# A change to a kernel

A Trainium2 kernel in raw Bass. Each change is traced through the code before it is run; then its result is given, and at the end why.

## The inputs

From the reference program:

~~~python
D_MODEL = 1024
BATCH = 1
SEQ = 256
DEPTH = 2
DEC_BATCH = 8
DEC_SEQ = 4
PAST_LEN = 2048
PAGE_SIZE = 128
N_META = 16
POOL_WINDOWS = (2, 4, 8, 16)
N_POOL_GROUPS = len(POOL_WINDOWS)
POOL_GROUP = D_MODEL // N_POOL_GROUPS
POOL_CTX = max(POOL_WINDOWS) - 1
CONV_WIDTH = 31
CONV_CTX = CONV_WIDTH - 1
D_FF = ((8 * D_MODEL // 3 + 255) // 256) * 256
N_EXPERTS = 8
TOP_K = 2
N_POOL_LAYERS = (DEPTH + 1) // 2
N_CONV_LAYERS = DEPTH // 2
DEEPNORM_ALPHA = float((2 * DEPTH) ** 0.25)
DEEPNORM_BETA = float((8 * DEPTH) ** -0.25)
LN_EPS = 1e-5
kernel_name = "hybrid_pool_conformer_deepnorm_moe_step"
_drawn_inputs = setup_inputs
def setup_inputs(seed: int = 0) -> dict:
    key = jax.random.key(seed)
    ks = jax.random.split(key, 32)
    n = lambda k, shape, s: jax.random.normal(k, shape, jnp.float32) * s
    D, F, E = D_MODEL, D_FF, N_EXPERTS
    NP, NC = N_POOL_LAYERS, N_CONV_LAYERS
    return {
        "x_prompt": n(ks[0], (BATCH, SEQ, D), 1.0),
        "x_sample": n(ks[1], (DEC_BATCH, DEC_SEQ, D), 1.0),
        "state_pool": n(ks[2], (NP, DEC_BATCH, POOL_CTX, D), 1.0),
        "state_conv": n(ks[3], (NC, DEC_BATCH, CONV_CTX, D), 0.5),
        "meta": n(ks[4], (N_META, D), 1.0),
        "pool_w": n(ks[5], (NP, N_POOL_GROUPS, POOL_GROUP, POOL_GROUP), DEEPNORM_BETA * POOL_GROUP ** -0.5),
        "pool_scale": 1.0 + n(ks[6], (NP, D), 0.1),
        "conv_w1": n(ks[7], (NC, D, 2 * D), D ** -0.5),
        "conv_b1": n(ks[8], (NC, 2 * D), 0.02),
        "conv_dw": n(ks[9], (NC, CONV_WIDTH, D), CONV_WIDTH ** -0.5),
        "conv_dw_b": n(ks[10], (NC, D), 0.02),
        "conv_ln_g": 1.0 + n(ks[11], (NC, D), 0.05),
        "conv_ln_b": n(ks[12], (NC, D), 0.02),
        "conv_w2": n(ks[13], (NC, D, D), DEEPNORM_BETA * D ** -0.5),
        "conv_b2": n(ks[14], (NC, D), 0.02),
        "ln_mix_g": 1.0 + n(ks[15], (DEPTH, D), 0.05),
        "ln_mix_b": n(ks[16], (DEPTH, D), 0.02),
        "ln_ffn_g": 1.0 + n(ks[17], (DEPTH, D), 0.05),
        "ln_ffn_b": n(ks[18], (DEPTH, D), 0.02),
        "ffn_w_gate": n(ks[19], (NP, D, F), D ** -0.5),
        "ffn_w_up": n(ks[20], (NP, D, F), D ** -0.5),
        "ffn_w_down": n(ks[21], (NP, F, D), DEEPNORM_BETA * F ** -0.5),
        "moe_router": n(ks[22], (NC, D, E), D ** -0.5),
        "moe_w_gate": n(ks[23], (NC, E, D, F), D ** -0.5),
        "moe_w_up": n(ks[24], (NC, E, D, F), D ** -0.5),
        "moe_w_down": n(ks[25], (NC, E, F, D), DEEPNORM_BETA * F ** -0.5),
    }
def setup_inputs(seed=0):
    import zlib
    import numpy as np
    out = dict(_drawn_inputs(seed))
    spreads = {}
    factors = {'conv_b1': 2.691,
     'conv_dw_b': 3.008,
     'conv_ln_g': 2.682,
     'conv_ln_b': 10.099,
     'conv_b2': 4.054}
    for name, (base, spread) in spreads.items():
        noise = np.random.default_rng([zlib.crc32(name.encode()), seed]).standard_normal(out[name].shape)
        drawn = base * np.exp(spread * noise) if base else spread * noise
        out[name] = __import__('jax').numpy.asarray(drawn.astype(out[name].dtype))
    for name, factor in factors.items():
        out[name] = (out[name] * factor).astype(out[name].dtype)
    return out
~~~

## The kernel

This version passes the check below. Parts that the changes do not touch are left out, as marked.

~~~python
from contextlib import ExitStack
import concourse.bass as bass
from concourse import mybir
F32 = mybir.dt.float32
F32R = mybir.dt.float32r
I32 = mybir.dt.int32
U32 = mybir.dt.uint32
ALU = mybir.AluOpType
ACT = mybir.ActivationFunctionType
AX = mybir.AxisListType
P = 128
RAW = 11
# ... lines 13 to 16 left out
def build_trunk(nc, x_prompt, x_sample, state_pool, state_conv, meta, pool_w, pool_scale, conv_w1,
# ... lines 18 to 21 left out
    D = x_prompt.shape[2]
    KC = D // P
    SEQ = x_prompt.shape[1]
    SB, ST_ = x_sample.shape[:2]
# ... lines 26 to 29 left out
    F = ffn_w_gate.shape[2]
    E = moe_router.shape[2]
    NPR = META + SEQ
    NS = SB * ST_
    NT = NPR + NS
    NM = SEQ + NS
    ALPHA = float(4) ** 0.25
    HALF = D // 2
    TW = 256
    TR = 2
    NJ = F // TW
    FC = F // P
    IN_ROWS = (P, P, NT - 2 * P)
    OUT_ROWS = (P, P, NM - 2 * P)
# ... lines 44 to 50 left out
    NB = NJ // 2 + 1
    BW = 2 * TW
# ... lines 53 to 65 left out
    with ExitStack() as ctx:
# ... lines 67 to 73 left out
        def const(name, shape, dt=F32):
            n = 4
            for s in shape[1:]:
                n *= s
            t = at(name, shape, dt, place[0])
            place[0] += (n + 31) // 32 * 32
            return t
# ... lines 81 to 83 left out
        ident = const("ident", [P, P])
        mean_mat = const("mean_mat", [P, P])
        ones = const("ones", [P, P])
        before = const("before", [P, P])
        slot_no = const("slot_no", [P, P])
        vec = const("vec", [P, 104 + KC * TAPS])
        eps = const("eps", [P, 1])
        router = const("router", [P, KC, E])
        logits = const("logits", [P, 3, E])
        top_v = const("top_v", [P, 3, 8])
        top_i = const("top_i", [P, 3, 8], U32)
        top_f = const("top_f", [P, 3, 2])
        prob = const("prob", [P, 3, 4])
# ... lines 97 to 106 stand in the diff
        std3 = const("std3", [P, 5])
        work = place[0]
        end = 229368
        def area(name, shape, dt, offset):
            n = 4
            for s in shape[1:]:
                n *= s
            assert work + offset + n <= end, (name, work + offset + n - end)
            return at(name, shape, dt, work + offset)
        XB = KC * NT * 4
        zT = area("zT", [P, KC, NT], F32, 0)
        x_hi = area("x_hi", [P, KC, NT], F32R, XB)
        x_lo = area("x_lo", [P, KC, NT], F32R, 2 * XB)
        A3 = 3 * XB
        PEXT = PCTX + NPR + SB * (PCTX + ST_)
        pext = area("pext", [P, KC, PEXT], F32, A3)
        dT = area("dT", [P, KC, NT], F32, A3 + KC * PEXT * 4)
# ... lines 124 to 140 left out
        uext = area("uext", [P, KC, UEXT], F32, A3)
        A4 = A3 + KC * UEXT * 4
        cacc = area("cacc", [P, KC, NM], F32, A4)
        unat = area("unat", [32, 2, D], F32, XB)
# ... lines 145 to 147 left out
        uc_hi = area("uc_hi", [P, NPE, UW], F32R, A4 + KC * NM * 4)
        uc_lo = area("uc_lo", [P, NPE, UW], F32R, A4 + KC * NM * 4 + NPE * UW * 4)
        sconv = at("sconv", [P, 2, D], F32, slot(4))
        prod = at("prod", [P, KC * SB * CCTX], F32, slot(4))
        st_t = at("st_t", [P, KC, CCTX * SB], F32, slot(5))
        cs = at("cs", [P, KC, NS], F32, slot(10))
        dw_lo = at("dw_lo", [P, TAPS, NPE], F32, slot(10) + 1024)
        dw_hi = at("dw_hi", [P, TAPS, NPE], F32R, slot(10) + 1536)
        diag_at = [(slot(8), slot(9)), (slot(6), slot(7)), (slot(4), slot(5))]
        diag_h = [at(f"diag_h{i}", [P, 2048], F32R, hi_at) for i, (hi_at, lo_at) in enumerate(diag_at)]
# ... lines 158 to 164 stand in the diff
        g_row = area("g_row", [P, D], F32, M0 + 4096)
        b_row = area("b_row", [P, D], F32, M0 + 8192)
        y_rows = area("y_rows", [P, D], F32, M0 + 12288)
# ... lines 168 to 173 stand in the diff
        ht_lo = area("ht_lo", [P, 2 * TR, P], F32R, M1 + 14336)
        yy = area("yy", [P, D], F32, 0)
        xg_rows = area("xg_rows", [P, D], F32, 4096)
        row_in = area("row_in", [P, E], U32, 8192)
        row_out = area("row_out", [P, E], U32, 8224)
        row_ys = area("row_ys", [P, 1], U32, 8256)
        row_f = area("row_f", [P, E], F32, 8288)
# ... lines 181 to 187 stand in the diff
        def sem(name):
            return ctx.enter_context(nc.semaphore(name))
        raw_landed = [sem(f"raw_landed{i}") for i in range(RAW)]
# ... lines 191 to 202 left out
        consts_ready = sem("consts_ready")
# ... lines 204 to 209 left out
        pool_step = sem("pool_step")
# ... lines 211 to 218 left out
        var_done = sem("var_done")
# ... lines 220 to 249 left out
        placed = sem("placed")
# ... lines 251 to 253 left out
        sel_ready = sem("sel_ready")
# ... lines 255 to 258 left out
        sums_loaded = sem("sums_loaded")
        rows_found = sem("rows_found")
        in_ready = sem("in_ready")
# ... lines 262 to 268 left out
        rows_ready = sem("rows_ready")
        last_stats = sem("last_stats")
# ... lines 271 to 276 stand in the diff
        xg_lo_done = sem("xg_lo_done")
        h_turned = sem("h_turned")
# ... lines 279 to 322 left out
        A_IN = 5
        A_CONV = A_IN + len(CONV_JOBS)
# ... lines 325 to 331 stand in the diff
        U_BANKS = (6, 7, 0, 1)
        Z_BEFORE = (0, KC, 2 * KC, 2 * KC)
# ... lines 334 to 346 left out
        def _(sp):
# ... lines 348 to 351 left out
            def load_vectors():
                rows = [(pool_scale[0:1], 1), (conv_b1[0:1], 2), (conv_dw_b[0:1], 1), (conv_ln_g[0:1], 1),
# ... lines 354 to 364 left out
            sp.dma_start(xin[META:P, 0, :], x_prompt[0, 0:P - META, :]).then_inc(x_landed[0], 16)
            sp.dma_start(xin[:, 1, :], x_prompt[0, P - META:2 * P - META, :]).then_inc(x_landed[1], 16)
            sp.dma_start(xin[META:META + NS, 2, :], x_sample.rearrange("b t d -> (b t) d")).then_inc(x_landed[2], 16)
# ... lines 368 to 384 left out
            def expert_tile(e, j):
                b = max(k for k in range(NB) if FIRST[k] <= j)
                at_tile = j - FIRST[b]
                if at_tile < 2 * halves(b):
                    w = (moe_w_gate, moe_w_up)[at_tile // halves(b)]
                    if b == NB - 1:
                        r0, rows, view = 0, D, wide
                    else:
                        r0, rows, view = at_tile % 2 * HALF, HALF, quad
                    cols = slice(b * BW, min((b + 1) * BW, F))
# ... lines 395 to 403 left out
            sp.dma_start(new_pool_prompt[0, 0], x_prompt[0, SEQ - PCTX:SEQ, :]).then_inc(stored, 16)
# ... lines 405 to 417 left out
            def load_sums():
                for i in range(3):
                    n = OUT_ROWS[i]
                    sp.dma_start(acc[0:n, i, :], sums_dram[P * i:P * i + n, :]).then_inc(sums_loaded, 16)
            def store_y(k):
                for i in range(3):
# ... lines 424 to 426 left out
                    else:
                        sp.dma_start(y_sample.rearrange("b t d -> (b t) d"), acc[0:NS, i, :]).then_inc(y_stored, 16)
# ... lines 429 to 478 left out
        def _(pool):
            pool.memset(ident[:], 0.0).then_inc(pool_step, 1)
            pool.wait_ge(pool_step, 1)
            pool.affine_select(out=ident[:], in_=ident[:], compare_op=ALU.not_equal, fill=1.0, base=0,
                               pattern=[[-1, P]], channel_multiplier=1).then_inc(consts_ready, 1)
            pool.memset(mean_mat[:], 1.0 / D).then_inc(consts_ready, 1)
            pool.memset(pext[:, :, 0:PCTX], 0.0).then_inc(ctx_zeroed, 1)
            pool.memset(eps[:], LN_EPS).then_inc(consts_ready, 1)
            pool.iota(slot_no[:], pattern=[[1, P]], base=0, channel_multiplier=0,
                      allow_small_or_imprecise_dtypes=True).then_inc(consts_ready, 1)
            pool.memset(ones[:], 1.0).then_inc(consts_ready, 1)
            pool.memset(before[:], 1.0).then_inc(pool_step, 1)
            pool.wait_ge(pool_step, 2)
            pool.affine_select(out=before[:], in_=before[:], compare_op=ALU.is_ge, fill=0.0, base=-1,
# ... lines 493 to 506 stand in the diff
            rows = bass.IndirectOffsetOnAxis
            def fetch(n, e):
                pool.indirect_dma_start(xg_rows[:], None, rows_dram, rows(row_in[:, e:e + 1], 0)).then_inc(xg_landed, 16)
            def add(n, e):
# ... lines 511 to 520 stand in the diff
                if e == 2:
                    pool.wait_ge(sums_stored, 64)
                    pool.wait_ge(out_ready, 1)
                elif e > 2:
                    pool.wait_ge(added, 16 * (e - 2))
                if e > 1:
                    add(e - 2, e - 2)
            pool.wait_ge(added, 16 * (E - 2))
            add(E - 2, E - 2)
            pool.wait_ge(added, 16 * (E - 1))
            pool.wait_ge(rows_stored, 48)
            pool.indirect_dma_start(z_rows[:], None, sums_dram, rows(row_out[:, E - 1:E], 0)).then_inc(z_landed, 16)
# ... lines 533 to 536 left out
            pool.indirect_dma_start(y_prompt[0], rows(row_out[:, E - 1:E], 0), y_rows[:], None,
                                    bounds_check=SEQ - 1, oob_is_err=False).then_inc(y_placed, 16)
            pool.indirect_dma_start(y_sample.rearrange("b t d -> (b t) d"), rows(row_ys[:], 0), y_rows[:], None,
                                    bounds_check=NS - 1, oob_is_err=False).then_inc(y_placed, 16)
# ... lines 541 to 547 stand in the diff
                        fetch(r * E + e, e)
                        if e:
                            pool.wait_ge(added, r * (16 * E) + 16 * (e - 1))
                            add(r * E + (e - 1), e - 1)
# ... lines 552 to 558 stand in the diff
            act.dma_start(xin[0:META, 2, :], x_prompt[0, 2 * P - META:SEQ, :]).then_inc(x_landed[2], 16)
            act.dma_start(spool[0:SB * PCTX, :], state_pool[0].rearrange("b j d -> (b j) d")).then_inc(spool_landed, 16)
            def hi(t, n=None):
# ... lines 562 to 571 left out
            for job, (i, half) in enumerate(IN_JOBS):
# ... lines 573 to 601 left out
            def norm(L, following, tile=None):
# ... lines 603 to 609 left out
                act.wait_ge(var_done, L + 1)
# ... lines 611 to 639 left out
            def diagonals(j, first, end):
                q, k0, k1 = DIAGS[j]
                n = k1 - k0
                for m in range(first, min(end, 2 * n)):
                    k, cols = k0 + m % n, slice(m % n * P, (m % n + 1) * P)
# ... lines 645 to 731 left out
            for k, (i, half) in enumerate(X_JOBS):
                n = OUT_ROWS[i]
                act.wait_ge(turned, T_XJ + k + 1)
                cols = slice(half * HALF, (half + 1) * HALF)
                act.copy(xn[0:n, i, cols], ps[(3 + k) % 8][0:n, :]).then_inc(rows_copied, 1)
            act.wait_ge(gap_ready, 1)
            act.activation(prob[:, :, 1:2], prob[:, :, 0:1], ACT.Exp).then_inc(exp_done, 1)
# ... lines 739 to 753 left out
            def one_expert(r, first, side, last):
# ... lines 755 to 757 left out
                kept = last and isinstance(r, int)
# ... lines 759 to 762 left out
                def silu(j):
                    w = halves(j) * TW
                    act.wait_ge(tile_used, t0 + (T_MOE + gate_end(j) + 1))
                    act.wait_ge(h_done, n * NB + (FC + j))
                    act.activation(sgn[:, 0:w], ps[(j + 1) % 2][:, 0:w], ACT.Silu).then_inc(silu_done, 1)
                def turn_evac(j):
                    k = halves(j) * TR
                    act.wait_ge(h_turned, n * NB + (j + 1))
# ... lines 771 to 803 left out
                for k in range(2):
                    act.activation(yy[:, k * HALF:(k + 1) * HALF], ps[6 + k][:, :], ACT.Copy,
                                   scale=share[:, bass.ds(first + side, 1)]).then_inc(yy_done, 1)
# ... lines 807 to 831 left out
        def _(pe):
            pe.wait_ge(consts_ready, N_CONSTS)
# ... lines 834 to 847 left out
            def keep_busy(count, bank=7):
                for _ in range(count):
                    pe.matmul(ps[bank][:, 0:P], mean_mat[:], mean_mat[:], start=True, stop=True)
# ... lines 851 to 885 left out
            def norm(L):
# ... lines 887 to 904 left out
                last.then_inc(var_done, 1)
                keep_busy(KEEP_BUSY, 3 if L == 0 else 7)
            def feature_block(banks, n, t, blocks, x_base=None):
                wh, wl = wide(w_hi[t % HIGH]), wide(w_lo[raw_slot(t)])
                for c in range(KC):
                    if x_base is not None:
                        pe.wait_ge(xlo_done, x_base + c + 1)
                    for bank, s in zip(banks, blocks):
                        cols = slice(s * P, (s + 1) * P)
# ... lines 914 to 933 left out
            for i in range(NJ):
# ... lines 935 to 938 left out
                for s in range(TR):
                    for c in range(KC):
                        cols = slice(c * P, (c + 1) * P)
# ... lines 942 to 968 left out
            for j, (q, k0, k1) in enumerate(DIAGS):
# ... lines 970 to 983 left out
                for k in range(k0, k1):
                    cols = slice((k - k0) * P, (k - k0 + 1) * P)
# ... lines 986 to 1007 left out
            for k, (i, half) in enumerate(X_JOBS):
# ... lines 1009 to 1015 left out
                n = OUT_ROWS[i]
# ... lines 1017 to 1021 left out
            keep_busy(4, bank=1)
            pe.wait_ge(mask_ready, 1)
            for i in range(3):
                for k in range(i + 1):
                    n = OUT_ROWS[k]
                    last = pe.matmul(ps[1][:, i * E:(i + 1) * E], (before if k == i else ones)[0:n, :], taken[0:n, k, :],
                              start=(k == 0), stop=(k == i))
            last.then_inc(placed, 1)
            for k in range(3):
                n = OUT_ROWS[k]
                last = pe.matmul(ps[2][:, 0:E], ones[0:n, :], taken[0:n, k, :], start=(k == 0), stop=(k == 2))
# ... lines 1033 to 1043 stand in the diff
                pe.wait_ge(xg_landed, 16 * g + 16)
                for half in range(2):
                    for c in range(4):
# ... lines 1047 to 1049 left out
            def one_expert(r, first, side, last):
# ... lines 1051 to 1053 left out
                def rows_block(bank, j, g):
# ... lines 1055 to 1068 left out
                def turn_h(j):
                    pe.wait_ge(h_done, n * NB + (FC + j + 1))
                    if j >= 2:
                        pe.wait_ge(ht_lo_done, n * NB + (j - 1))
# ... lines 1073 to 1075 left out
                def down(j, g):
                    pe.wait_ge(ht_lo_done, n * NB + (j + 1))
                    for i in range(halves(j)):
# ... lines 1079 to 1084 left out
                        for s, half in steps:
                            cols = slice(half * HALF, (half + 1) * HALF)
# ... lines 1087 to 1093 left out
                for j in range(NB):
# ... lines 1095 to 1098 left out
                    pe.wait_ge(silu_done, n * NB + (FC + max(0, j - 1)))
# ... lines 1100 to 1102 left out
                    pe.wait_ge(h_done, n * NB + (FC + max(0, j - 1)))
# ... lines 1104 to 1108 left out
                turn_h(NB - 1)
                if not last:
                    gather_turn(n + 1)
                down(NB - 1, TE - 1)
            def one_pass(r):
# ... lines 1114 to 1117 left out
                else:
                    with pe.Fori(0, E // 2 - 1) as d:
                        for side in range(2):
# ... lines 1121 to 1130 stand in the diff
            with pe.If(largest > P):
                with pe.Fori(1, 3) as r:
                    for k in range(len(FINDS)):
# ... lines 1134 to 1137 left out
        def _(dve):
# ... lines 1139 to 1143 left out
            def lo(t, n=None):
                dve.wait_ge(hi_ready, t + 1 if n is None else n * TE + (t + 1))
                dve.tensor_tensor(w_lo[raw_slot(t)][:], raw[raw_slot(t)][:], w_hi[t % HIGH][:],
                                  ALU.subtract).then_inc(split_ready, 1)
            for job, (i, half) in enumerate(IN_JOBS):
# ... lines 1149 to 1152 left out
                elif half == 0 and i == 2:
                    dve.wait_ge(turned, job + 1)
                    dve.tensor_copy(pext[:, 0:4, PCTX + 2 * P:PCTX + NPR], src[:, :, 0:META])
                    for c in range(4):
                        last = dve.tensor_copy(pext_s[:, c, :, PCTX:PCTX + ST_],
                                               src[:, c, META:META + NS].rearrange("p (b j) -> p b j", b=SB))
# ... lines 1159 to 1164 stand in the diff
                    dve.wait_ge(pooled, c + 1)
                    dve.scalar_tensor_tensor(out=zT[:, c, :], in0=ps[c][:, 0:NT], scalar=v(V_SCALE + c),
                                             in1=zT[:, c, :], op0=ALU.mult, op1=ALU.add).then_inc(z_done, 1)
            dve.wait_ge(evac_v, 3)
            dve.wait_ge(ctx_zeroed, 1)
            for g, w in enumerate(WINDOWS):
# ... lines 1171 to 1201 left out
            def norm(L):
# ... lines 1203 to 1210 left out
                for c in range(KC):
                    dve.tensor_tensor(z(c), z(c), ps[0][:, 0:n], ALU.subtract).then_inc(xc_done, 1)
# ... lines 1213 to 1226 left out
                for c in range(KC):
                    dve.scalar_tensor_tensor(out=z(c), in0=z(c), scalar=v(g + c), in1=rs[:, 0:n],
                                             op0=ALU.mult, op1=ALU.mult).then_inc(yg_done, 1)
# ... lines 1230 to 1235 left out
            dve.scalar_tensor_tensor(out=vec[:, V_B2:V_B2 + KC], in0=vec[:, V_FB:V_FB + KC], scalar=ALPHA,
                                     in1=vec[:, V_B2:V_B2 + KC], op0=ALU.mult, op1=ALU.add).then_inc(gains_ready, 1)
            norm(0)
            def state_products(t):
                m = CCTX - t
                first = st_t[:, 0, t * SB:t * SB + 1]
                rows = bass.AP(tensor=first.tensor, offset=first.offset,
# ... lines 1243 to 1251 left out
            for i in range(NJ):
                lo(2 * i + 2)
                lo(2 * i + 3)
                if i == 0:
                    dve.wait_ge(turned, T_CONVJ)
                    link(dve.tensor_copy(dw_hi[:], dw_cols[:, :, Q0:KC]))
                    dve.tensor_tensor(dw_lo[:], dw_cols[:, :, Q0:KC], dw_hi[:], ALU.subtract).then_inc(dw_lo_ready, 1)
# ... lines 1259 to 1271 left out
                for s in range(2):
                    q = 2 * i + s
                    dve.wait_ge(silu_done, q + 1)
                    dve.tensor_tensor(h[:, q, :], sg[s][:], ps[2 * (q % 4) + 1][:, 0:NT], ALU.mult).then_inc(h_done, 1)
            for i in range(-1, NJ):
                if 0 <= i < NJ - 1:
                    lo(T_DOWN + i + 2)
                if i + 1 < NJ:
# ... lines 1280 to 1283 left out
                    dve.tensor_tensor(h_lo[k][:], h[:, 2 * i + 2:2 * i + 4, :], h_hi[k][:],
                                      ALU.subtract).then_inc(jlo_done, 1)
            for c in range(KC):
# ... lines 1287 to 1291 left out
                dve.tensor_tensor(zT[:, c, :], zT[:, c, :], ps[c][:, 0:NT], ALU.add).then_inc(z_done, 1)
# ... lines 1293 to 1314 left out
            def sample_tap(c, d):
# ... lines 1316 to 1322 left out
                dve.scalar_tensor_tensor(out=out, in0=uext_s[:, c, :, 0:ST_ - d], scalar=v(V_DW + KC * k + c),
                                         in1=held, op0=ALU.mult, op1=ALU.add).then_inc(conv_step, 1)
                convolved.append(KC + c)
            def uc_low(c):
                dve.wait_ge(uc_hi_done, c + 1)
                dve.tensor_tensor(uc_lo[:, c, :], uext[:, Q0 + c, META:META + UW], uc_hi[:, c, :],
                                  ALU.subtract).then_inc(uc_lo_done, 1)
            for i in range(NW1 // 2):
# ... lines 1331 to 1340 left out
                for s in range(2):
# ... lines 1342 to 1346 left out
                    dve.scalar_tensor_tensor(out=uext_s[:, q, :, :],
                                             in0=src[:, NPR:NT].rearrange("p (b j) -> p b j", b=SB), scalar=v(V_B1 + q),
                                             in1=sg[s][:, NPR:NT].rearrange("p (b j) -> p b j", b=SB),
                                             op0=ALU.add, op1=ALU.mult).then_inc(u_done, 1)
# ... lines 1351 to 1367 left out
            dve.tensor_tensor(cacc[:, SHARED, 0:SEQ], cacc[:, SHARED, 0:SEQ], ps[2 + SHARED - Q0][:, 0:SEQ],
                              ALU.add).then_inc(rows_convolved, 1)
# ... lines 1370 to 1373 left out
            for i in range(NW2):
                lo(T_W2 + 2 + i)
                dve.wait_ge(tile_used, T_W2 + i + 1)
                for s in range(2):
                    q = 2 * i + s
                    dve.wait_ge(scaled, KC + q + 1)
                    dve.tensor_tensor(zT[:, q, META:NT], zT[:, q, META:NT], ps[q][:, 0:NM], ALU.add).then_inc(z_done, 1)
# ... lines 1381 to 1395 left out
            dve.tensor_tensor(prob[:, :, 0:1], top_v[:, :, 1:2], top_v[:, :, 0:1], ALU.subtract).then_inc(gap_ready, 1)
            link(dve.tensor_copy(top_f[:], top_i[:, :, 0:2]))
            for i in range(3):
                for k, pick in enumerate((pick1, pick2)):
                    last = dve.tensor_scalar(pick[:, i, :], slot_no[:, 0:E], top_f[:, i, k:k + 1], None, ALU.is_equal)
            link(last)
            for i in range(3):
                n = OUT_ROWS[i]
                last = dve.tensor_tensor(taken[0:n, i, :], pick1[0:n, i, :], pick2[0:n, i, :], ALU.add)
            last.then_inc(mask_ready, 1)
            dve.wait_ge(exp_done, 1)
# ... lines 1407 to 1424 stand in the diff
                shape = [P, e1 - e0, 3, P]
                dve.tensor_tensor(sel[:, e0:e1, :, :], slot_no[:].unsqueeze(1).unsqueeze(1).to_broadcast(shape),
                                  slot_of[:, :, e0:e1].rearrange("p i e -> p e i").unsqueeze(3).to_broadcast(shape),
# ... lines 1428 to 1457 stand in the diff
                dve.tensor_copy(row_out[:], row_f[:]).then_inc(out_ready, 1)
            output_rows(0)
            def rows_stats(k, i):
                n = OUT_ROWS[i]
                for half in range(2):
                    dve.bn_stats(stats[0:n, i, half, :],
                                 acc[0:n, i, half * HALF:(half + 1) * HALF]).then_inc(fin_half, 1)
                dve.wait_ge(fin_half, 6 * k + 2 * i + 2)
                dve.bn_aggr(mv[0:n, i, :], stats[0:n, i, :, :].rearrange("p a b -> p (a b)")).then_inc(fin_stats, 1)
            def rows_center(k, i):
                n = OUT_ROWS[i]
                dve.wait_ge(fin_stats, 3 * k + i + 1)
                dve.scalar_tensor_tensor(out=acc[0:n, i, :], in0=acc[0:n, i, :], scalar=mv[0:n, i, 0:1],
                                         in1=g_row[0:n, :], op0=ALU.subtract, op1=ALU.mult).then_inc(fin_g, 1)
            def rows_scale(k, i):
                n = OUT_ROWS[i]
                dve.wait_ge(fin_std, 3 * k + i + 1)
                dve.reciprocal(std3[0:n, i:i + 1], std3[0:n, i:i + 1]).then_inc(fin_recip, 1)
                dve.wait_ge(fin_g, 3 * k + i + 1)
                dve.wait_ge(fin_recip, 3 * k + i + 1)
                dve.scalar_tensor_tensor(out=acc[0:n, i, :], in0=acc[0:n, i, :], scalar=std3[0:n, i:i + 1],
                                         in1=b_row[0:n, :], op0=ALU.mult, op1=ALU.add).then_inc(fin_out, 1)
            def xg_low(g):
                for k in range(2):
                    dve.wait_ge(xg_hi_done, 2 * g + (k + 1))
                    dve.tensor_tensor(xg_lo[:, 4 * k:4 * k + 4, :],
                                      ps[1 + 2 * k][:, :].rearrange("p (c n) -> p c n", c=4),
                                      xg_hi[:, 4 * k:4 * k + 4, :], ALU.subtract).then_inc(xg_lo_done, 1)
            def one_expert(r, first, side, last):
# ... lines 1487 to 1489 left out
                kept = last and isinstance(r, int)
# ... lines 1491 to 1493 left out
                def mult(j):
                    w = halves(j) * TW
                    dve.wait_ge(silu_done, n * NB + (FC + j + 1))
                    dve.wait_ge(tile_used, n * TE + (T_MOE + up_end(j) + 1))
                    dve.tensor_tensor(hn[:, 0:w], sgn[:, 0:w], ps[2 + (j + 1) % 2][:, 0:w], ALU.mult).then_inc(h_done, 1)
                def turn_low(j):
                    k = halves(j) * TR
                    dve.wait_ge(ht_hi_done, n * NB + (j + 1))
                    dve.tensor_tensor(ht_lo[:, 0:k, :], ps[4 + j % 2][:, 0:k * P].rearrange("p (c n) -> p c n", c=k),
                                      ht_hi[:, 0:k, :], ALU.subtract).then_inc(ht_lo_done, 1)
                for j in range(NB):
                    a = FIRST[j] + AHEAD
# ... lines 1506 to 1511 stand in the diff
                        ahead(a + 2)
# ... lines 1513 to 1521 stand in the diff
                        ahead(a + 5)
# ... lines 1523 to 1539 stand in the diff
                ahead(TE + AHEAD - 1)
            def last_rows():
                dve.wait_ge(z_landed, 16)
                for k in range(2):
                    cols = slice(k * HALF, (k + 1) * HALF)
# ... lines 1545 to 1548 left out
                    dve.scalar_tensor_tensor(out=yy[:, cols], in0=ps[6 + k][:, :], scalar=share[:, E - 1:E],
                                             in1=z_rows[:, cols], op0=ALU.mult, op1=ALU.add).then_inc(yy_done, 1)
                    dve.wait_ge(yy_done, 2 * E - 1 + k)
                    dve.bn_stats(stats[:, 3, k, :], yy[:, cols]).then_inc(last_step, 1)
# ... lines 1553 to 1555 left out
                dve.scalar_tensor_tensor(out=y_rows[:], in0=yy[:], scalar=mv[:, 3, 0:1], in1=g_row[:],
                                         op0=ALU.subtract, op1=ALU.mult).then_inc(last_step, 1)
# ... lines 1558 to 1560 left out
                dve.scalar_tensor_tensor(out=y_rows[:], in0=y_rows[:], scalar=std3[:, 3:4], in1=b_row[:],
                                         op0=ALU.mult, op1=ALU.add).then_inc(rows_ready, 1)
            def sample_rows():
                link(dve.tensor_scalar(small[:, 0:1], row_f[:, E - 1:E], float(SEQ), None, ALU.is_lt))
                link(dve.tensor_scalar(small[:, 0:1], small[:, 0:1], 65536.0, float(SEQ), ALU.mult, ALU.subtract))
                link(dve.tensor_tensor(row_ys[:], row_f[:, E - 1:E], small[:, 0:1], ALU.add))
            def one_pass(r):
# ... lines 1568 to 1574 left out
                else:
                    with dve.Fori(0, E // 2 - 1) as d:
                        for side in range(2):
                            one_expert(r, 2 * d, side, False)
# ... lines 1579 to 1584 stand in the diff
            largest = dve.value_load(most_i[0:1, 0:1], min_val=0, max_val=NM)
            with dve.If(largest > P):
                dve.wait_ge(y_placed, 32)
                with dve.Fori(1, 3) as r:
                    dve.wait_ge(gathered, r * (2 * E))
                    dve.wait_ge(added, r * (16 * E))
                    dve.tensor_scalar(slot_of[:, :, 0:E], slot_of[:, :, 0:E], float(P), None,
                                      ALU.subtract).then_inc(slots_moved, 1)
# ... lines 1593 to 1601 stand in the diff
                    xg_low(r * E)
                    one_pass(r)
                dve.wait_ge(sums_loaded, 96)
                for i in range(3):
                    rows_stats(1, i)
                for i in range(3):
                    rows_center(1, i)
                for i in range(3):
                    rows_scale(1, i)
_INS = ['x_prompt', 'x_sample', 'state_pool', 'state_conv', 'meta', 'pool_w', 'pool_scale', 'conv_w1', 'conv_b1',
# ... lines 1612 to 1632 left out
~~~

## The check

Each version is built for the chip and then run in the instruction-level simulator with its race detector on. The run must end, and the outputs must be finite and agree with the reference within bounds. A version can fail by a data race, a semaphore race, a deadlock, NaN or inf, wrong values, a read of memory that it has not written, or a refusal by the build. The simulator fills memory that was never written with NaN and refuses most reads of bytes that still belong to an earlier tile.

## Change 1, to the kernel above

~~~diff
--- before.py
+++ after.py
@@ -97,10 +97,11 @@
         pick1 = const("pick1", [P, 3, E])
         pick2 = const("pick2", [P, 3, E])
         taken = const("taken", [P, 3, E])
-        GC = E + 2
-        gate = const("gate", [P, 3, GC])
+        GC = 2 * E + 2
+        row_cols = const("row_cols", [P, 3, GC], F32R)
+        any_row = const("any_row", [P, 1], U32)
         slot_of = const("slot_of", [P, 3, E + 1])
-        trash = const("trash", [P, 2])
+        trash = const("trash", [P, 5])
         most = const("most", [P, 1])
         most_i = const("most_i", [P, 1], I32)
         mv = const("mv", [P, 4, 2])
@@ -158,7 +159,7 @@
         diag_l = [at(f"diag_l{i}", [P, 2048], F32R, lo_at) for i, (hi_at, lo_at) in enumerate(diag_at)]
         M0 = XB
         xn = area("xn", [P, 3, D], F32, M0)
-        sel = area("sel", [P, E, 3, P], F32, M0 + 12288)
+        sel = area("sel", [P, E, 3, P], F32R, M0 + 12288)
         acc = area("acc", [P, 3, D], F32, M0 + 24576)
         logits_t = area("logits_t", [E, NM], F32, M0 + 24576)
         z_rows = area("z_rows", [P, D], F32, M0)
@@ -168,6 +169,7 @@
         M1 = M0 + 36864
         xg_hi = area("xg_hi", [P, KC, P], F32R, M1)
         xg_lo = area("xg_lo", [P, KC, P], F32R, M1 + 4096)
+        hn_all = area("hn_all", [P, D], F32, M1 + 8192)
         hn = area("hn", [P, BW], F32, M1 + 8192)
         sgn = area("sgn", [P, BW], F32, M1 + 10240)
         ht_hi = area("ht_hi", [P, 2 * TR, P], F32R, M1 + 12288)
@@ -181,7 +183,9 @@
         share = area("share", [P, E], F32, 8320)
         small = area("small", [P, 8], F32, 8352)
         stats = area("stats", [P, 4, 2, 6], F32, 8384)
-        found = area("found", [P, 1 + E * (GC + 1)], F32, 8576)
+        gate = area("gate", [P, 3, E], F32, 9280)
+        found = area("found", [P, 1 + E + E * (GC + 1)], F32, 8576)
+        assert 8576 + 4 * (1 + E + E * (GC + 1)) <= 9280
         rows_dram = nc.dram_tensor("rows_dram", (NM, D), F32, kind="Internal").ap()
         sums_dram = nc.dram_tensor("sums_dram", (NM + P, D), F32, kind="Internal").ap()
         ps = [ctx.enter_context(nc.psum_tensor(f"bank{i}", [P, 512], F32)) for i in range(8)]
@@ -271,6 +275,9 @@
         last_std = sem("last_std")
         first_half = sem("first_half")
         rows_moved = sem("rows_moved")
+        warmed = sem("warmed")
+        first_found = sem("first_found")
+        gate_step = sem("gate_step")
         found_moved = sem("found_moved")
         last_step = sem("last_step")
         xg_hi_done = sem("xg_hi_done")
@@ -325,7 +332,7 @@
         A_U = A_CONV + len(U_JOBS)
         AHEAD = 5
         EARLY_TILES = 3
-        FINDS = ((0, 1, 4), (1, 4, 5), (4, E, 6))
+        FINDS = ((0, E // 2, 5), (E // 2, E, 6))
         MEAN_LAG = 2
         KEEP_BUSY = 12
         MEAN_AHEAD = 4
@@ -493,14 +500,15 @@
                                pattern=[[1, P]], channel_multiplier=-1).then_inc(consts_ready, 1)
             for t in (logits, taken, slot_of):
                 pool.memset(t[:], 0.0 if t is not slot_of else NEG).then_inc(consts_ready, 1)
-            pool.memset(gate[:], 0.0).then_inc(pool_step, 1)
+            pool.iota(any_row[:], pattern=[[1, 1]], base=0, channel_multiplier=1).then_inc(consts_ready, 1)
+            pool.memset(row_cols[:].bitcast(F32), 0.0).then_inc(pool_step, 1)
             pool.iota(trash[:, 0:1], pattern=[[1, 1]], base=NM, channel_multiplier=1,
                       allow_small_or_imprecise_dtypes=True).then_inc(consts_ready, 1)
             pool.iota(trash[:, 1:2], pattern=[[1, 1]], base=-NM, channel_multiplier=-1,
                       allow_small_or_imprecise_dtypes=True).then_inc(consts_ready, 1)
             pool.wait_ge(pool_step, 3)
-            pool.memset(gate[:, :, 0:1], 1.0).then_inc(consts_ready, 1)
-            pool.iota(gate[:, :, GC - 1:GC], pattern=[[P, 3], [1, 1]], base=0, channel_multiplier=1,
+            pool.memset(row_cols[:, :, 0:1].bitcast(F32), 1.0).then_inc(consts_ready, 1)
+            pool.iota(trash[:, 2:5], pattern=[[P, 3]], base=0, channel_multiplier=1,
                       allow_small_or_imprecise_dtypes=True).then_inc(consts_ready, 1)
             pool.wait_ge(var_done, 2)
             pool.memset(uext[:, :, 0:CCTX], 0.0).then_inc(ctx_zeroed, 1)
@@ -511,10 +519,12 @@
                 pool.wait_ge(yy_done, 2 * n + 2)
                 pool.indirect_dma_start(sums_dram, rows(row_out[:, e:e + 1], 0), yy[:], None,
                                         compute_op=ALU.add).then_inc(added, 16)
+            pool.wait_ge(var_done, 4)
+            pool.indirect_dma_start(hn_all[:], None, x_prompt[0], rows(any_row[:], 0)).then_inc(warmed, 16)
             pool.wait_ge(rows_stored, 48)
             pool.wait_ge(in_ready, 1)
             fetch(0, 0)
-            pool.wait_ge(in_ready, 3)
+            pool.wait_ge(in_ready, 2)
             for e in range(1, E):
                 pool.wait_ge(gathered, 2 * e)
                 fetch(e, e)
@@ -541,7 +551,7 @@
             with pool.If(largest > P):
                 pool.indirect_dma_start(sums_dram, rows(row_out[:, E - 1:E], 0), yy[:], None).then_inc(added, 16)
                 for r in (1, 2):
-                    pool.wait_ge(in_ready, r * 3 + 3)
+                    pool.wait_ge(in_ready, r * 2 + 2)
                     pool.wait_ge(out_ready, r + 1)
                     for e in range(E):
                         pool.wait_ge(gathered, r * (2 * E) + 2 * e)
@@ -552,7 +562,7 @@
                     pool.wait_ge(added, r * (16 * E) + 16 * (E - 1))
                     add(r * E + (E - 1), E - 1)
                     pool.wait_ge(added, r * (16 * E) + 16 * E)
-        N_CONSTS = 13
+        N_CONSTS = 14
         @block.scalar
         def _(act):
             act.dma_start(xin[0:META, 0, :], meta).then_inc(x_landed[0], 16)
@@ -1033,11 +1043,11 @@
             last.then_inc(counted, 1)
             def find_rows(r, k):
                 e0, e1, bank = FINDS[k]
-                pe.wait_ge(sel_ready, r * len(FINDS) + (k + 1))
+                pe.wait_ge(sel_ready, r * len(FINDS) + (k + 2))
                 for e in range(e0, e1):
                     for i in range(3):
                         n = OUT_ROWS[i]
-                        last = pe.matmul(ps[bank][:, GC * e:GC * (e + 1)], sel[0:n, e, i, :], gate[0:n, i, :],
+                        last = pe.matmul(ps[bank][:, GC * e:GC * (e + 1)], sel[0:n, e, i, :], row_cols[0:n, i, :],
                                          start=(i == 0), stop=(i == 2))
                 last.then_inc(rows_found, 1)
             def gather_turn(g):
@@ -1121,10 +1131,17 @@
                             one_expert(r, 2 * d, side, False)
                     for side in range(2):
                         one_expert(r, E - 2, side, side == 1)
+            pe.wait_ge(sel_ready, 1)
+            for i in range(3):
+                n = OUT_ROWS[i]
+                last = pe.matmul(ps[1][:, 0:2], sel[0:n, 0, i, :], row_cols[0:n, i, GC - 2:GC],
+                                 start=(i == 0), stop=(i == 2))
+            last.then_inc(first_found, 1)
             for k in range(len(FINDS)):
                 pe.wait_ge(acc_ready, FINDS[k][2] - 2)
                 find_rows(0, k)
-            keep_busy(8, bank=1)
+            pe.wait_ge(in_ready, 1)
+            keep_busy(4, bank=1)
             one_pass(0)
             pe.wait_ge(flag_ready, 1)
             largest = pe.value_load(most_i[0:1, 0:1], min_val=0, max_val=NM)
@@ -1159,6 +1176,7 @@
                     last.then_inc(evac_v, 1)
             dve.wait_ge(consts_ready, N_CONSTS)
             link(dve.tensor_scalar(recip[:], slot_no[:, 0:16], 1.0, None, ALU.add))
+            dve.tensor_copy(row_cols[:, :, GC - 1], trash[:, 2:5])
             link(dve.reciprocal(recip[:], recip[:]))
             def residual(chunks):
                 for c in chunks:
@@ -1407,18 +1425,13 @@
             link(dve.tensor_scalar(prob[:, :, 2:3], prob[:, :, 1:2], 1.0, None, ALU.add))
             link(dve.reciprocal(prob[:, :, 2:3], prob[:, :, 2:3]))
             link(dve.tensor_tensor(prob[:, :, 3:4], prob[:, :, 1:2], prob[:, :, 2:3], ALU.mult))
-            dve.wait_ge(placed, 1)
             for i in range(3):
                 last = dve.tensor_scalar(pick1[:, i, :], pick1[:, i, :], prob[:, i, 2:3], None, ALU.mult)
             link(last)
+            dve.wait_ge(placed, 1)
             for i in range(3):
                 last = dve.scalar_tensor_tensor(out=slot_of[:, i, 0:E], in0=ps[1][:, i * E:(i + 1) * E], scalar=1.0,
                                                 in1=taken[:, i, :], op0=ALU.add, op1=ALU.mult)
-            for i in range(3):
-                n = OUT_ROWS[i]
-                last = dve.scalar_tensor_tensor(out=gate[0:n, i, 1:1 + E], in0=pick2[0:n, i, :],
-                                                scalar=prob[0:n, i, 3:4], in1=pick1[0:n, i, :],
-                                                op0=ALU.mult, op1=ALU.add)
             link(last)
             link(dve.tensor_scalar(slot_of[:, :, 0:E], slot_of[:, :, 0:E], 1.0, None, ALU.subtract))
             def select(e0, e1):
@@ -1428,30 +1441,41 @@
                                   ALU.is_equal).then_inc(sel_ready, 1)
             found_at = found[:, 0:GC * E].rearrange("p (e c) -> p e c", c=GC)
             found_row = found_at[:, :, GC - 1]
-            def input_rows(k):
-                e0, e1, bank = FINDS[k]
-                cols = slice(GC * e0, GC * e1)
-                dve.tensor_copy(row_in[:, e0:e1], ps[bank][:, cols].rearrange("p (e c) -> p e c", c=GC)[:, :, GC - 1])\
-                    .then_inc(in_ready, 1)
-                dve.tensor_copy(found[:, cols], ps[bank][:, cols]).then_inc(found_moved, 1)
+            def found_share(c):
+                return found[:, c:c + E * (GC + 1)].rearrange("p (e c) -> p e c", c=GC + 1)[:, :, 0]
             select(0, 1)
-            select(1, 4)
             dve.wait_ge(turned, T_XJ + len(X_JOBS))
-            dve.wait_ge(rows_found, 1)
-            input_rows(0)
-            select(4, E)
+            for i in range(3):
+                n = OUT_ROWS[i]
+                last = dve.scalar_tensor_tensor(out=gate[0:n, i, :], in0=pick2[0:n, i, :], scalar=prob[0:n, i, 3:4],
+                                                in1=pick1[0:n, i, :], op0=ALU.mult, op1=ALU.add)
+            last.then_inc(gate_step, 1)
+            dve.wait_ge(first_found, 1)
+            dve.tensor_copy(row_in[:, 0:1], ps[1][:, 1:2]).then_inc(in_ready, 1)
+            dve.wait_ge(gate_step, 1)
+            dve.tensor_copy(row_cols[:, 0:2, 1:1 + E], gate[:, 0:2, :])
+            dve.tensor_copy(row_cols[0:NS, 2, 1:1 + E], gate[0:NS, 2, :]).then_inc(gate_step, 1)
+            dve.wait_ge(gate_step, 2)
+            dve.tensor_tensor(row_cols[:, 0:2, 1 + E:1 + 2 * E], gate[:, 0:2, :], row_cols[:, 0:2, 1:1 + E], ALU.subtract)
+            dve.tensor_tensor(row_cols[0:NS, 2, 1 + E:1 + 2 * E], gate[0:NS, 2, :], row_cols[0:NS, 2, 1:1 + E],
+                              ALU.subtract).then_inc(gate_step, 1)
+            dve.wait_ge(gate_step, 3)
+            select(1, E // 2)
+            select(E // 2, E)
             dve.wait_ge(counted, 1)
             link(dve.tensor_reduce(most[:], ps[2][:, 0:E], AX.X, ALU.max))
             dve.tensor_copy(most_i[:], most[:]).then_inc(flag_ready, 1)
-            for k in (1, 2):
-                dve.wait_ge(rows_found, k + 1)
-                input_rows(k)
+            dve.wait_ge(rows_found, 1)
+            dve.tensor_copy(found[:, 0:GC * (E // 2)], ps[5][:, 0:GC * (E // 2)]).then_inc(found_moved, 1)
+            dve.wait_ge(rows_found, 2)
+            dve.tensor_copy(found[:, GC * (E // 2):GC * E], ps[6][:, GC * (E // 2):GC * E]).then_inc(found_moved, 1)
+            dve.wait_ge(found_moved, 2)
+            dve.tensor_copy(row_in[:, 1:E], found_row[:, 1:E]).then_inc(in_ready, 1)
             def output_rows(r):
                 dve.wait_ge(found_moved, r * len(FINDS) + len(FINDS))
                 dve.tensor_scalar(row_f[:], found_at[:, :, 0], trash[:, 1:2], trash[:, 0:1], ALU.mult,
                                   ALU.add).then_inc(rows_moved, 1)
-                dve.tensor_copy(share[:], found[:, 1:].rearrange("p (e c) -> p e c", c=GC + 1)[:, :, 0])\
-                    .then_inc(rows_moved, 1)
+                dve.tensor_tensor(share[:], found_share(1), found_share(1 + E), ALU.add).then_inc(rows_moved, 1)
                 dve.wait_ge(rows_moved, r * 3 + 2)
                 dve.tensor_tensor(row_f[:], row_f[:], found_row, ALU.add).then_inc(rows_moved, 1)
                 dve.wait_ge(rows_moved, r * 3 + 3)
@@ -1506,6 +1530,9 @@
                     ahead(a)
                     if halves(j) == 2:
                         ahead(a + 1)
+                    if kept and j == NB - 2:
+                        dve.wait_ge(sums_loaded, 48)
+                        rows_stats(0, 0)
                     if j:
                         turn_low(j - 1)
                     if halves(j) == 2:
@@ -1513,9 +1540,10 @@
                         ahead(a + 3)
                     else:
                         ahead(a + 1)
+                    if kept and j == NB - 2:
+                        rows_stats(0, 1)
                     if kept and j == NB - 1:
-                        for i in range(2):
-                            rows_center(0, i)
+                        rows_center(0, 2)
                     mult(j)
                     if 0 < j < NB - 1:
                         ahead(a + 4)
@@ -1523,17 +1551,14 @@
                     elif j:
                         ahead(a + 2)
                     if kept and j == NB - 2:
-                        dve.wait_ge(sums_loaded, 48)
-                        for i in range(3):
-                            rows_stats(0, i)
+                        rows_stats(0, 2)
                         dve.wait_ge(rows_landed, 32)
+                        for i in range(2):
+                            rows_center(0, i)
                 if kept:
-                    rows_center(0, 2)
-                    for i in range(2):
+                    for i in range(3):
                         rows_scale(0, i)
                 turn_low(NB - 1)
-                if kept:
-                    rows_scale(0, 2)
                 if not last:
                     xg_low(n + 1)
                 ahead(TE + AHEAD - 2)
@@ -1579,6 +1604,7 @@
                     for side in range(2):
                         one_expert(r, E - 2, side, side == 1)
             xg_low(0)
+            dve.wait_ge(warmed, 16)
             one_pass(0)
             last_rows()
             dve.wait_ge(flag_ready, 1)
@@ -1593,9 +1619,11 @@
                     dve.wait_ge(slots_moved, r)
                     for e0, e1, bank in FINDS:
                         select(e0, e1)
-                    for k in range(len(FINDS)):
+                    for k, (e0, e1, bank) in enumerate(FINDS):
                         dve.wait_ge(rows_found, r * len(FINDS) + (k + 1))
-                        input_rows(k)
+                        dve.tensor_copy(found[:, GC * e0:GC * e1], ps[bank][:, GC * e0:GC * e1]).then_inc(found_moved, 1)
+                    dve.wait_ge(found_moved, r * len(FINDS) + len(FINDS))
+                    dve.tensor_copy(row_in[:], found_row).then_inc(in_ready, 2)
                     output_rows(r)
                     for j in range(EARLY_TILES):
                         lo(T_MOE + j, r * E)
~~~

### Trace

1. The diff, in its order:
 - Constants: `GC` 10 to 18; `row_cols` [P,3,18] F32R replaces const `gate`; new `any_row`; `trash` has 5 columns.
 - Areas: `sel` becomes F32R; `hn_all` is at M1+8192; `gate` moves to area 9280; `found` grows.
 - Semaphores and tables: `warmed`, `first_found`, `gate_step`; `FINDS` has two entries, banks 5 and 6.
 - Pool: iota of `any_row`, memsets through bitcast, iota into `trash[:, 2:5]`, a warm-up indirect DMA into `hn_all`, new `in_ready` thresholds; `N_CONSTS` is 14.
 - PE: `find_rows` waits k+2; a small matmul goes to `ps[1][:, 0:2]`; `keep_busy` shrinks behind `in_ready`.
 - DVE: index copy to `row_cols`, hi/lo gate split, early `row_in[:, 0:1]`, merged row copies, two-term `share`, reordered final statistics, `wait_ge(warmed, 16)`, and changed later rounds.

2. Constants. `any_row` adds one increment to `consts_ready`. The memset of column 0 keeps one, and the moved index iota keeps one. Thus 13 becomes 14. `pool_step` reaches 3 through the `row_cols` memset, and Pool waits for 3 before rewriting column 0. DVE copies `trash[:, 2:5]` into column 17 after 14 increments, so both producers precede it. Constant space grows by 224-128+32 = 128 bytes, since `trash` stays in 32; the total has left-out terms.

3. Area space. `found` has 1+8+8*19 = 161 words, 644 bytes, ending at 9220, below 9280. `gate` takes 96 bytes and ends at 9376. XB is 8*304*4 = 9728, so `gate` lies over `zT`. Are X-job transposes still reading `zT`? DVE writes `gate` only after `dve.wait_ge(turned, T_XJ + len(X_JOBS))`, which closes that.

4. Select counts. Round 0 runs select(0,1), select(1,4), select(4,8), giving 3. `find_rows(0,0)` waits 2 and `(0,1)` waits 3. Round 1 adds 4 and 5; its waits are 2+2 and 2+3. Round 2 adds 6 and 7 and waits for 6 and 7. Counts agree. The last block ends at column 144 of 512.

5. Bank 1. Can the small matmul overwrite ranks that DVE is reading? It waits `sel_ready` 1; DVE issues select(0,1) after linking the `slot_of` operations that read `ps[1]`. `keep_busy(4, bank=1)` waits `in_ready` 1, attached to the DVE read of `ps[1][:, 1:2]`. Both directions are ordered. Banks 5 and 6 keep `acc_ready` thresholds 3 and 4.

6. Columns. The small matmul reads columns 16 and 17. Column 17 holds the index, column 16 initial zero. DVE later writes column 16 as expert 7's low gate, but first waits `first_found` 1. That read/write pair is closed. Gate rows are full for i = 0,1 and 0:32 for i = 2; the copies use exactly those extents, and the matmul uses n=32 there.

7. Values. Index 287 needs nine mantissa bits, and selection entries are 0 or 1. Gate is split as hi plus residual. `found_share(1)` reads word 1+19e = 18e+(1+e), the hi entry; `found_share(9)` reads 18e+(9+e), the low entry. Expert 7 gives words 134 and 142, inside 161. Empty slots get zeros, and the `trash` expression supplies their output row.

8. Input rows. Round 0 makes two increments of `in_ready`; Pool waits 1 for fetch 0 and 2 for later fetches. Round 1 adds 2 to make 4, matching r*2+2; round 2 makes 6. `found_moved` rises by two per round. The single increment by 2 on a compute instruction deserves suspicion: the Trainium skill's overview lists compute increments as 1. No printed builder check settles a refusal, so this remains a lesser risk. The bitcast memsets feeding an F32R matmul are also unsettled by the Trainium skill.

9. Final statistics. `rows_stats` still runs in order 0,1,2 and increments `fin_half` 2,4,6, matching 2*i+2. The first follows `sums_loaded` 48. Centers 0 and 1 follow `rows_landed` 32; center 2 comes later in DVE order, and scales follow all centers. Numeric waits remain in sequence.

10. Warm-up area, earlier owners. Region `hn_all` is XB+45056 to XB+49152. A3 is XB+19456, so this is A3+25600 to A3+29696. `uext` ends at A3+8*334*4 = A3+10688, while `cacc` ends at A3+19904 and `uc_hi` begins there, with `uc_lo` behind it up to A3+29056. Pool waits `var_done` 4. The convolution and its own normalization precede the w2 result and that fourth variance, so the named earlier owners are past. Left-out scratch areas cannot be judged.

11. Warm-up area, later owners. `hn` spans M1+8192 to M1+10240 and `sgn` spans M1+10240 to M1+12288. The DMA's 4096 bytes cover both. DVE runs `dve.wait_ge(warmed, 16)` before its first `mult`, protecting its writes to `hn`. What protects `sgn`, which ACT writes?

12. ACT's first write is `act.activation(sgn[:, 0:w], ps[(j + 1) % 2]..., ACT.Silu)`. With n=0,j=0 it waits `h_done` FC+0, already met by the dense FFN, and `tile_used` through the gate tiles. Group 0 has gate tiles 0 and 1 and up tiles 2 and 3. `EARLY_TILES` is 3, and the first `ahead` inside `one_expert` is for tile 5, after the DVE warm wait. Gate tiles 0 and 1 need no split from beyond that wait. PE also needs the gathered rows' hi and lo; `xg_low(0)` is issued before `dve.wait_ge(warmed, 16)`. Thus this path does not inherit `warmed`.

13. Does fetch 0 provide the order? Pool issues warm-up, then `fetch(0, 0)`, and PE waits `xg_landed` 16. Pool never waits `warmed`. The Trainium skill's DMA page says two DMAs through the same engine or queue are not ordered in their writes, and the earlier DMA's full semaphore proves its landing. Issuing fetch later does not by itself make Pool wait for the warm-up writes; whether PE's wait on `xg_landed`, and through PE ACT's, also covers them is left open here. No hunk adds a wait to ACT or PE on `warmed`. No wait on `warmed` orders the DMA write and the Silu write to `sgn`, although real timing would normally leave a long interval.

14. Weighing. Counts, columns, banks and the move of `gate` hold. The increment by 2 and F32R initialization carry a smaller build risk. The strongest suspicion is the warm-up's upper 2 KiB against ACT's first Silu: DVE's wait covers only `hn` before `mult`. The forecast is a data race on `sgn`, with the reservation that left-out lines or a simulator treating one queue as ordered could hide it.

Verdict before the run: it fails with a data race (chance of passing: 42 in 100).

### Result

The version passed the check. It also gave the right result on a Trainium2 chip.

## Why change 1 passed

A near version read memory that it had not written, or went out of bounds:

~~~text
RuntimeError: Attempt to read data for sbuf tensor gate_162 (id: 119) accessed memory that's potentially conflicting with
  - zT_101 (line 73, 
~~~

From that version to this one:

~~~diff
--- before.py
+++ after.py
@@ -1141,5 +1141,6 @@
                 pe.wait_ge(acc_ready, FINDS[k][2] - 2)
                 find_rows(0, k)
-            keep_busy(4, bank=7)
+            pe.wait_ge(in_ready, 1)
+            keep_busy(4, bank=1)
             one_pass(0)
             pe.wait_ge(flag_ready, 1)
@@ -1453,7 +1454,9 @@
             dve.tensor_copy(row_in[:, 0:1], ps[1][:, 1:2]).then_inc(in_ready, 1)
             dve.wait_ge(gate_step, 1)
-            dve.tensor_copy(row_cols[:, :, 1:1 + E], gate[:]).then_inc(gate_step, 1)
+            dve.tensor_copy(row_cols[:, 0:2, 1:1 + E], gate[:, 0:2, :])
+            dve.tensor_copy(row_cols[0:NS, 2, 1:1 + E], gate[0:NS, 2, :]).then_inc(gate_step, 1)
             dve.wait_ge(gate_step, 2)
-            dve.tensor_tensor(row_cols[:, :, 1 + E:1 + 2 * E], gate[:], row_cols[:, :, 1:1 + E],
+            dve.tensor_tensor(row_cols[:, 0:2, 1 + E:1 + 2 * E], gate[:, 0:2, :], row_cols[:, 0:2, 1:1 + E], ALU.subtract)
+            dve.tensor_tensor(row_cols[0:NS, 2, 1 + E:1 + 2 * E], gate[0:NS, 2, :], row_cols[0:NS, 2, 1:1 + E],
                               ALU.subtract).then_inc(gate_step, 1)
             dve.wait_ge(gate_step, 3)
~~~

The place most easily broken is the new home of `gate`. In the old kernel it was a `const`, zeroed by Pool over its whole extent. It is now `area("gate", [P, 3, E], F32, 9280)`, 96 bytes inside the 9728 bytes of `zT`, with no memset.

The DVE loop writes `gate[0:n, i, :]`. `OUT_ROWS[2]` is 288-256 = 32, so block 2 gets 32 partitions and the other 96 still hold bytes of `zT`.

The near version copied `gate[:]` whole into `row_cols[:, :, 1:1 + E]` and subtracted from `gate[:]` whole. Its message names a read of `gate` conflicting with `zT`, which fits those partitions; which of the two reads stopped it is not printed, likely the copy, which comes first.

This version reads `gate[:, 0:2, :]` and `gate[0:NS, 2, :]`, with `NS` = 32: exactly what was written. `row_cols` partitions from 32 up in block 2 keep Pool's zeros in those columns, and `find_rows` reads only `row_cols[0:n, i, :]`.

The deciding rule, that bytes belonging to an earlier tile may not be read, comes from the check and the message. `keep_busy` also changed between the versions, but the message does not concern it.

The trace in hindsight. Step 14 went wrong in moving from no printed wait on `warmed` in ACT or PE, which steps 11 to 13 read correctly off the printed lines, to a forecast race on `sgn`. Step 13 cited the skill's rule that two DMAs on one queue are unordered; step 14 then forecast that the detector would report the Silu write against the warm-up, though it named left-out lines and the simulator's queue order as reservations. No report came, and the chip result was right. Neither shows which order protects `sgn`.

Step 3 closed the move of `gate` on "`turned`" alone, which orders the X-job transposes but says nothing of partitions never written. Step 6 did state that the copies "use exactly those extents", yet did not join this to the `zT` bytes under `gate[32:, 2, :]`. `OUT_ROWS` and the `gate` area line showed it before the run.

Step 8's doubt about `.then_inc(in_ready, 2)` and the bitcast memsets was unfounded for the build, which accepted both.

To carry over. When a zeroed constant becomes an unzeroed area over an older tensor, compare each read's partitions and blocks with those written, especially in the short last block.
